# A change to a kernel

A Trainium2 kernel in raw Bass. Each change is traced through the code before it is run; then its result is given, and at the end why.

## The inputs

From the reference program:

~~~python
D_MODEL = 1024
BATCH = 1
SEQ = 512
DEPTH = 2
MEM_LEN = 256
D_FF = 2816
D_CONV = 512
CONV_WIDTH = 31
D_SGU = 512
SGU_GROUPS = 4
SGU_CHUNK = 128
SGU_GROUP_DIM = D_SGU // SGU_GROUPS
NSA_HEADS = 8
NSA_KV_GROUPS = 2
NSA_HEADS_PER_GROUP = NSA_HEADS // NSA_KV_GROUPS
NSA_HEAD_DIM = 64
CMP_LEN = 32
CMP_STRIDE = 16
SEL_BLOCK = 64
TOP_N = 16
WINDOW = 512
Q_BLOCK = 128
X_HEADS = 4
X_HEAD_DIM = 128
N_BRANCHES = 3
NEG_INF = -1e30
FORCE_SCORE = 1e4
EPS = 1e-6
COLS_CONV = 2 * D_CONV
COLS_SGU = 2 * D_SGU
COLS_Q = NSA_HEADS * NSA_HEAD_DIM
COLS_KV = 3 * 2 * NSA_KV_GROUPS * NSA_HEAD_DIM
COLS_NSA_GATE = NSA_HEADS * 3
COLS_MERGE = N_BRANCHES * D_MODEL
IN_COLS = COLS_CONV + COLS_SGU + COLS_Q + COLS_KV + COLS_NSA_GATE + COLS_MERGE
SPLITS = [COLS_CONV,
          COLS_CONV + COLS_SGU,
          COLS_CONV + COLS_SGU + COLS_Q,
          COLS_CONV + COLS_SGU + COLS_Q + COLS_KV,
          COLS_CONV + COLS_SGU + COLS_Q + COLS_KV + COLS_NSA_GATE]
~~~

The reference program's inputs, by name, type and shape:

~~~text
x: float32 [1, 512, 1024]
mem: float32 [1, 256, 1024]
norm_ffn1: float32 [2, 1024]
ffn1_wi: float32 [2, 1024, 5632]
ffn1_wo: float32 [2, 2816, 1024]
norm_mix: float32 [2, 1024]
w_in: float32 [2, 1024, 6424]
conv_w: float32 [2, 31, 512]
conv_b: float32 [2, 512]
conv_ln_g: float32 [2, 512]
conv_ln_b: float32 [2, 512]
conv_out: float32 [2, 512, 1024]
sgu_norm: float32 [2, 512]
sgu_ws: float32 [2, 4, 128, 128]
sgu_b: float32 [2, 4, 128]
sgu_out: float32 [2, 512, 1024]
nsa_q_norm: float32 [2, 64]
nsa_k_norm: float32 [2, 3, 64]
cmp_pe: float32 [2, 2, 32, 64]
cmp_w1: float32 [2, 2, 2048, 64]
cmp_w2: float32 [2, 2, 64, 64]
nsa_out: float32 [2, 512, 1024]
w_out: float32 [2, 1024, 1024]
norm_xattn: float32 [2, 1024]
mem_norm: float32 [2, 1024]
xq: float32 [2, 1024, 512]
xkv: float32 [2, 1024, 1024]
xq_norm: float32 [2, 128]
xk_norm: float32 [2, 128]
xo: float32 [2, 512, 1024]
norm_ffn2: float32 [2, 1024]
ffn2_wi: float32 [2, 1024, 5632]
ffn2_wo: float32 [2, 2816, 1024]
~~~

## The kernel

This version passes the check below. Parts that the changes do not touch are left out, as marked.

~~~python
from contextlib import ExitStack
import concourse.bass as bass
from concourse import mybir
F32 = mybir.dt.float32
F32R = mybir.dt.float32r
BF16 = mybir.dt.bfloat16
ALU = mybir.AluOpType
ACT = mybir.ActivationFunctionType
AX_X = mybir.AxisListType.X
P = 128
EPS = 1e-6
NEG = -1e30
def trunk(nc, x, mem, norm_ffn1, ffn1_wi, ffn1_wo, norm_mix, w_in, conv_w, conv_b, conv_ln_g,
# ... lines 14 to 16 left out
    _, T, D = x.shape
    L = norm_ffn1.shape[0]
    M = mem.shape[1]
    F = ffn1_wo.shape[1]
    CONV_W, DC = conv_w.shape[1:]
    GROUPS, CHUNK = sgu_b.shape[1:]
    DS = sgu_norm.shape[1]
    DH = nsa_q_norm.shape[1]
# ... lines 25 to 32 left out
    KD = D // P
    KB = DC // P
    TT = T // P
    FT = F // P
# ... lines 37 to 40 left out
    PAIRS = HEADS // KVG
    NG = 3 * HEADS
    slope = [2.0 ** (-8.0 * (h + 1) / HEADS) for h in range(HEADS)]
    CH = [8, 8, FT - 16]
    FFN = 2 * FT + 3 * KD
    U_MIX = FFN
    U_CONV = U_MIX
    U_KV = U_CONV + 8
# ... lines 49 to 51 left out
    U_NG = U_Q1 + 1
    U_QP2 = U_NG + 2
# ... lines 54 to 57 left out
    U_XO = U_XQ + 4
    U_F2 = U_XO + 4
    U = U_F2 + FFN
    assert U % 4 == 0
    ctx = ExitStack()
    with ctx:
        def sb(name, shape, dt=F32):
            return ctx.enter_context(nc.sbuf_tensor(name, shape, dt))
# ... lines 66 to 68 left out
        xT = sb("xT", [P, KD, T])
# ... lines 70 to 75 left out
        qT = sb("qT", [P, 4, T])
# ... lines 77 to 83 left out
        tmp3 = sb("tmp3", [P, 3, T])
# ... lines 85 to 100 left out
        bdon = sb("bdon", [P, P])
# ... lines 102 to 115 left out
        g8 = sb("g8", [P, PAIRS + 1])
        islope = sb("islope", [P, PAIRS])
# ... lines 118 to 124 stand in the diff
        cacc = convb[:, 4 * TP:4 * TP + 4 * T].rearrange("p (j t) -> p j t", j=4)
        HL = CMP_LEN // 2
# ... lines 127 to 133 left out
        xnat = big[:, :].rearrange("p (a d) -> p a d", a=TT)
        sil, sr, hb = tmp3[:, 0, :], tmp3[:, 1, :], tmp3[:, 2, :]
# ... lines 136 to 149 left out
        ctab = convb[:, 0:4 * P].rearrange("p (a c) -> p a c", a=4)
        G_F1, G_MIX, G_X, G_MEM, G_F2 = 0, 8, 16, 24, 32
# ... lines 152 to 155 left out
        pg = ctx.enter_context(nc.psum_tensor("pg", [P, 4, T], F32))
        pA = ctx.enter_context(nc.psum_tensor("pA", [P, 4, T], F32))
        pS, pT, pO = pA[:, 0:2, :], pA[:, 2, :], pA[:, 3, :]
# ... lines 159 to 169 left out
            c = COLS[s % TT]
            return [(b, k) for b in range(2) for k in range(c + 1)] + [(2, 0)]
# ... lines 172 to 179 stand in the diff
                order.append((i - 1, g))
                seq.append((i - 1, g))
            if i in EXTRA:
                order.append(EXTRA[i])
# ... lines 184 to 216 left out
        def sig(name, per_layer, lead=0):
            rises[name] = (per_layer, lead)
            return ctx.enter_context(nc.semaphore(name))
        def risen(s, layer, n):
            per_layer, lead = rises[s.name]
            return layer * per_layer + (lead + n)
# ... lines 223 to 226 left out
        evac = sig("evac", U, 8)
# ... lines 228 to 233 left out
        stat_rt = sig("stat_rt", 11)
# ... lines 235 to 241 stand in the diff
        cmp_act = sig("cmp_act", 1)
# ... lines 243 to 248 left out
        ng_in = sig("ng_in", 1)
        ng_sig = sig("ng_sig", 1)
# ... lines 251 to 257 left out
        sg_cp = sig("sg_cp", TT)
        sg_mm = sig("sg_mm", TT)
# ... lines 260 to 300 left out
        xo_l = sig("xo_l", 4)
# ... lines 302 to 319 stand in the diff
        pconst = ctx.enter_context(nc.semaphore("pconst"))
        block = ctx.enter_context(nc.Block())
# ... lines 322 to 325 left out
        def _(sp):
            for a in range(TT):
                sp.dma_start(xnat[:, a, :], x[0, a * P:(a + 1) * P, :]).then_inc(pro_ld, 16)
            def k_rows(w):
                return w.rearrange("(k p) c -> p k c", p=P)
            def unit(l, u, i, src, kt=KD):
                s = u % 2
                sp.wait_ge(split_l, risen(split_l, l, u - 1 + 4 * i))
                half = kt // 2
                for h in (1, 0):
                    sp.dma_start(raw[:, s, h * half:(h + 1) * half, :], src(h, half))\
                        .then_inc(landed[s], 16)
# ... lines 338 to 341 left out
            def at_col(w, c0, width=P):
                def src(h, half):
                    return k_rows(w)[:, h * half:(h + 1) * half, bass.ds(c0, width)]
                return src
# ... lines 346 to 351 stand in the diff
                for half in range(2):
                    r = slice(half * DH, (half + 1) * DH)
                    for i in range(2):
                        rows = cmp_w1[l][i].rearrange("(j d) e -> d j e", d=DH)
                        for x in range(2):
                            load_small(w1[i][x][r, :, :], rows[:, x * HL:(x + 1) * HL, :])
                        load_small(w2[r, i, :], cmp_w2[l][i])
            def ffn(l, u, wi, wo, before_last=None):
                ft = 0
                for ch, n in enumerate(CH):
                    if before_last and ch == len(CH) - 1:
                        before_last(l)
                    with sp.Fori(0, n // 2) as i:
                        for c in range(4):
                            a, b = divmod(c, 2)
                            c0 = i * (2 * P) + (b * F + (ft + a) * P)
                            unit(l, u + c, i, at_col(wi, c0))
                    u += 2 * n
                    rows_ = wo[ft * P:(ft + n) * P, :]
                    with sp.Fori(0, KD // 4) as i:
                        for c in range(4):
                            unit(l, u + c, i, at_col(rows_, i * (4 * P) + c * P), n)
                    u += KD
                    ft += n
            with sp.Fori(0, L) as l:
# ... lines 377 to 388 left out
                def pair_loads(u, j):
                    sp.wait_ge(split_l, risen(split_l, l, u - 1))
# ... lines 391 to 399 left out
                for i in range(2):
                    u = U_NG + i
                    sp.wait_ge(split_l, risen(split_l, l, u - 1))
# ... lines 403 to 414 left out
                for n in range(24):
# ... lines 416 to 418 left out
                    else:
                        sp.wait_ge(split_l, risen(split_l, l, u - 1))
# ... lines 421 to 427 left out
                    if n == 18:
                        sp.wait_ge(st_mm, risen(st_mm, l, NSTEP))
                        sp.dma_start(memn, mem[0].rearrange("(a p) d -> p a d", p=P))\
                            .then_inc(memld, 16)
                for u0, w, n in ((U_XKV, xkv[l], 8), (U_WO, w_out[l], 8), (U_XQ, xq[l], 4)):
                    with sp.Fori(0, n // 4) as i:
                        for c in range(4):
                            unit(l, u0 + c, i, at_col(w, i * (4 * P) + c * P))
# ... lines 436 to 439 left out
                for c in range(4):
                    unit(l, U_XO + c, 0, two_tiles(xo[l], 2 * c))
# ... lines 442 to 451 stand in the diff
            pool.sem_inc(split_l, risen(split_l, 0, 0))
            pool.memset(ident[:, :], 0.0)
            pool.memset(ones[:, :], 1.0)
            pool.memset(bdon[:, :], 0.0)
# ... lines 456 to 521 left out
        def _(pe):
            mm = pe.matmul
            def unit(l, u, i, kt, rh, rl, n=T, before=None, between=None):
                s = u % 4
                pe.wait_ge(split_l, risen(split_l, l, u + 1 + 4 * i))
                pe.wait_ge(evac, risen(evac, l, u - 3 + 4 * i))
                o = pg[:, s, 0:n]
                for k in range(kt):
                    if before:
                        before(k)
                    mm(o, wH[:, s, k, :], rh(k), start=(k == 0), stop=False)
                    if between:
                        between()
                    mm(o, wH[:, s, k, :], rl(k), start=False, stop=False)
                    if between:
                        between()
                    last = mm(o, wL[:, s, k, :], rh(k), start=False, stop=(k == kt - 1))
                    if k == kt - 1:
                        last.then_inc(unit_mm, 1)
                    if between:
                        between()
            def stat(l, s, weights, n=T):
                pe.wait_ge(stat_in, risen(stat_in, l, s + 1 if s < 6 else s))
                mm(pO[:, 0:n], weights[:, :], sacc[:, 0:n], start=True, stop=True)\
                    .then_inc(stat_mm, 1)
            def within(n, piece):
                done = [0]
                def between():
                    done[0] += 1
                    if done[0] == n:
                        piece()
                return between
            gH, gL = (lambda k: gxH[:, k, :]), (lambda k: gxL[:, k, :])
# ... lines 555 to 558 left out
            def ffn(l, u, f, n_norm, s_norm):
                ft = 0
                for ch, n in enumerate(CH):
                    first = 0
                    if ch == 0:
                        for c in range(4):
                            unit(l, u + c, 0, KD, gH, gL,
                                 before=norm_ready(l, n_norm) if c == 0 else None,
                                 between=within(14, lambda: stat(l, s_norm, ones))
                                 if c == 1 and s_norm else None)
                            if c == 1 and s_norm == 0:
                                stat(l, s_norm, ones)
                        first = 1
                    with pe.Fori(first, n // 2) as i:
                        for c in range(4):
                            unit(l, u + c, i, KD, gH, gL)
                    u += 2 * n
                    def hid(k):
                        pe.wait_ge(hid_l, risen(hid_l, l, f * FT + ft + k + 1))
# ... lines 578 to 583 stand in the diff
                return pe.transpose(dst, src, ident[0:k, 0:k])
# ... lines 585 to 587 left out
            for k in range(KD):
                if k >= 4:
                    pe.wait_ge(pro_cp, k - 4 + 1)
# ... lines 591 to 606 stand in the diff
                    pe.wait_ge(t_free, risen(t_free, l, n + 1))
                    pe.wait_ge(evac, risen(evac, l, U_KV + 4 + 2 * n))
# ... lines 609 to 618 stand in the diff
                for j in range(3, 8):
# ... lines 620 to 627 stand in the diff
                def cmp_ready(k):
# ... lines 629 to 632 left out
                unit(l, U_Q0, 0, KD, gH, gL, before=cmp_ready)
                for i in range(2):
                    for j in range(CMP_LEN):
                        for g in range(KVG):
                            r = slice(g * DH, (g + 1) * DH)
                            last = mm(pA[r, 2 + g, 32 * i:32 * i + NCMP],
# ... lines 639 to 659 left out
                for j in range(1, 8):
                    unit(l, U_SGU + j, 0, KD, gH, gL)
                    if j == 1:
                        stat(l, 4, bdon, NCMP)
                        v_rows(1)
                    if j == 2:
                        stat(l, 5, bdon)
                    if 3 <= j < 7:
                        v_squares(j - 3)
                unit(l, U_Q1, 0, KD, gH, gL)
                for i in range(2):
                    unit(l, U_NG + i, 0, 4, lambda k: gxH[:, 4 * i + k, :],
# ... lines 672 to 678 stand in the diff
                    last.then_inc(ng_tr, 1)
                def v_turned(c):
# ... lines 681 to 687 stand in the diff
                    for g in range(GROUPS):
                        last = turn(pT[:, g * P:(g + 1) * P], vG[:, g, c * P:(c + 1) * P])
                    last.then_inc(sg_tr, 1)
                def mixed(c):
                    pe.wait_ge(sg_cp, risen(sg_cp, l, c + 1))
                    if c == 0:
                        pe.wait_ge(stat_rt, risen(stat_rt, l, 8))
                    if c:
                        pe.wait_ge(sg_out, risen(sg_out, l, c))
                    for g in range(GROUPS):
                        last = mm(pO[:, g * P:(g + 1) * P], sq[:, c % 2, g * P:(g + 1) * P],
                                  wsT[:, g, :], start=True, stop=True)
                    last.then_inc(sg_mm, 1)
                def scores(key):
# ... lines 702 to 704 left out
                    if isinstance(key, str):
                        j = int(key[1:])
                        pe.wait_ge(q_ok, risen(q_ok, l, j + 1))
# ... lines 708 to 722 left out
                def t_bank(key):
# ... lines 724 to 726 left out
                    else:
                        pe.wait_ge(sg_cp, risen(sg_cp, l, TT))
# ... lines 729 to 776 left out
                def branch(n, between=None):
# ... lines 778 to 783 left out
                    unit(l, branch_unit_of(n), 0, KB, lambda k: hH[:, BR[br] + k, :],
                         lambda k: hL[:, BR[br] + k, :], before=ready if n % 8 == 0 else None,
                         between=between)
                def opening(p):
                    if p in (0, 3, 6, 10):
                        v_turned((0, 3, 6, 10).index(p))
                    if p in (5, 9, 12, 15):
# ... lines 791 to 797 stand in the diff
                    if p == 13:
                        scores((0, 1))
                def attention(i, p):
# ... lines 801 to 803 left out
                    elif i in EXTRA and p == 3 * EXTRA_AT[i]:
                        middle(EXTRA[i], {"q2": 8, "mean": 9, "var": 10, "q3": 11}[EXTRA[i]])
                    elif p in (1, 8):
                        if i < NS:
                            scores((i, p // 8))
                    elif p == 16:
# ... lines 810 to 813 left out
                def every(step, piece):
                    done = [0]
                    def between():
# ... lines 817 to 820 left out
                between = every(4, opening)
# ... lines 822 to 825 left out
                for i in range(1, NS + 1):
                    between = every(2, lambda p: attention(i, p))
# ... lines 828 to 845 left out
                def xv_turned(i):
                    pe.wait_ge(evac, risen(evac, l, U_XKV + 6 + 2 * i))
# ... lines 848 to 888 left out
                def x_scores(h):
# ... lines 890 to 893 left out
                    pe.wait_ge(evac, risen(evac, l, U_XQ + h + 1))
# ... lines 895 to 925 left out
                for j in range(4):
                    unit(l, U_XQ + j, 0, KD, lambda k: xnorm_tile(hH, gxH, k),
                         lambda k: xnorm_tile(hL, gxL, k),
                         before=norm_ready(l, 2) if j == 0 else None,
                         between=every(3, lambda p: beside_queries(j, p)))
                def xo_tile(m, ks):
                    s, at = (U_XO + m // 2) % 4, m % 2 * 4
                    o = pg[:, (U_XO + m) % 4, :]
                    if ks[0] == 0:
                        pe.wait_ge(split_l, risen(split_l, l, U_XO + m // 2 + 1))
                        if m < 4:
                            pe.wait_ge(evac, risen(evac, l, U_XO + m - 3))
# ... lines 938 to 962 left out
                    xo_tile(m, range(4))
# ... lines 964 to 977 stand in the diff
            def copy(o, i, **kw):
                return act.activation(o, i, ACT.Copy, **kw)
            def split(l, u, i=0):
                s, n = u % 2, rows_of(u)
                act.wait_ge(landed[s], risen(landed[s], l, 32 * (u // 2 + 1) + 64 * i))
                if u in (U_F2, U_F2 + 1):
                    act.wait_ge(xo_mm, risen(xo_mm, l, 2 * (u - U_F2) + 2))
                elif u == U_F2 + 2:
# ... lines 986 to 988 left out
                copy(wH[:, u % 4, 0:n, :], raw[:, s, 0:n, :]).then_inc(split_h, 1)
            def ahead(l, u, i=0):
                if u + 3 < U + 2:
                    assert made[0] == u + 3
                    made[0] += 1
# ... lines 994 to 1000 stand in the diff
                    elif u0 == U_XO:
                        act.wait_ge(evac, risen(evac, l, u0 + k - 3))
                    elif u0 is None:
                        act.wait_ge(pro_cp, k + 1)
                    else:
                        act.wait_ge(evac, risen(evac, l, u0 + k + 1))
                    copy(dst(k), xT[:, k, :], scale=col(gain + k)).then_inc(gx_h, 1)
                def square(k):
                    act.wait_ge(sq_used, risen(sq_used, l, KD * n + k - 1))
                    act.activation(sq[:, k % 2, :], xT[:, k, :], ACT.Square).then_inc(sq_done, 1)
                if u0 is None:
                    for k in range(KD):
                        high(k)
                for k in range(KD):
                    if u0 is not None:
                        if u0 == U_XO:
# ... lines 1017 to 1024 stand in the diff
                    for k in range(KD):
                        square(k)
            def root(l, s, dst, scale, n=T):
# ... lines 1028 to 1052 stand in the diff
                          (conv_ln_g, P_LG), (conv_ln_b, P_LB), (sgu_norm, P_SG),
                          (xq_norm, P_XQ), (xk_norm, P_XK)):
                n = g.shape[1] // P
                act.dma_start(ctab[at:at + n, 0:L, :], g.rearrange("l (a b) -> a l b", b=P))\
                  .then_inc(pro_par, 16)
            for half in range(2):
                cols = slice(half * DH, (half + 1) * DH)
                for g, at in ((nsa_q_norm.rearrange("l (a c) -> a l c", a=1), P_NQ),
                              (nsa_k_norm.rearrange("l a c -> a l c"), P_NK),
                              (cmp_pe.rearrange("l i a c -> i a l c")[0], P_PE),
# ... lines 1063 to 1072 stand in the diff
            act.wait_ge(par_in, 1)
            norm(0, 0, G_F1, gx_tile, None)
            with act.Fori(0, L) as l:
# ... lines 1076 to 1078 left out
                ffn(l, 0, (1, G_MIX, gx_tile))
                def conv_gate(j):
                    act.wait_ge(evac, risen(evac, l, U_CONV + 2 * j + 2))
                    act.activation(sil, tb[:, 1, :], ACT.Sigmoid).then_inc(conv_sig, 1)
                ahead(l, U_CONV)
                ahead(l, U_CONV + 1)
# ... lines 1085 to 1103 left out
                for j in range(8):
# ... lines 1105 to 1111 left out
                    act.wait_ge(evac, risen(evac, l, U_SGU + j + 1))
                    dst = vG[:, j, :] if j < 4 else uG[:, j - 4, :]
                    act.activation(dst, tb[:, j % 2, :], ACT.Gelu_apprx_tanh).then_inc(gelu, 1)
# ... lines 1115 to 1124 left out
                def v_out(c):
                    act.wait_ge(sg_tr, risen(sg_tr, l, c + 1))
                    if c >= 2:
                        act.wait_ge(sg_mm, risen(sg_mm, l, c - 1))
                    copy(sq[:, c % 2, :], pT).then_inc(sg_cp, 1)
                def merge_gate(n):
                    t = tb[:, n % 2, :]
                    act.wait_ge(evac, risen(evac, l, gate_unit(n) + 1))
# ... lines 1133 to 1156 left out
                def turned_out(s, g):
# ... lines 1158 to 1163 left out
                    copy(pt[0:rows, n % RING, 0:m], pT[0:rows, 0:m]).then_inc(st_out, 1)
                def pair_high(j):
                    if j == 0:
                        copy(hH[:, BR["C"], :], qT[:, 0, :]).then_inc(c_h, 1)
                        return
                    act.wait_ge(pv, risen(pv, l, GRP[last_group(TT * j + TT - 1)] + 1))
                    copy(hH[:, BR["C"] + j, :], pO).then_inc(c_h, 1)
# ... lines 1171 to 1180 stand in the diff
                v_out(3)
                ahead(l, gate_unit(0))
                exps(0, 0)
                ahead(l, gate_unit(1))
                exps(0, 1)
                act.wait_ge(sg_out, risen(sg_out, l, TT))
                for k in range(KB):
                    copy(hH[:, BR["B"] + k, :], uG[:, k, :]).then_inc(br_h, 1)
                weighted(0)
                merge_gate(0)
                for i in range(1, NS + 1):
                    n = len(groups(i - 1))
                    if i == 5:
                        act.wait_ge(pv, risen(pv, l, GRP[last_group(3)] + 1))
                        copy(qT[:, 0, :], pO).then_inc(o_st, 1)
# ... lines 1196 to 1216 left out
                    ahead(l, gate_unit(i + 1))
# ... lines 1218 to 1224 left out
                        turned_out(i - 1, g)
# ... lines 1226 to 1232 stand in the diff
                        for k in range(KB):
# ... lines 1234 to 1239 left out
                def merged_high(m):
# ... lines 1241 to 1243 left out
                    copy(merged_tile(hH, gxH, m), mrg[:, m, :]).then_inc(m_h, 1)
# ... lines 1245 to 1282 left out
                def x_square(h):
                    act.wait_ge(evac, risen(evac, l, U_XQ + h + 1))
                    if h >= 2:
                        act.wait_ge(xst_mm, risen(xst_mm, l, XSTEP["z", h - 2] + 1))
                    act.activation(sq[:, h % 2, :], qT[:, h, :], ACT.Square).then_inc(x_sq, 1)
# ... lines 1288 to 1299 left out
                def x_turned_out(h, a):
# ... lines 1301 to 1303 left out
                    copy(xpt[:, a, :], pT).then_inc(xst_out, 1)
                def x_high(h):
                    act.wait_ge(xpv, risen(xpv, l, h + 1))
                    copy(hH[:, h, :], pO).then_inc(xo_h, 1)
# ... lines 1308 to 1324 left out
                ahead(l, U_XO)
# ... lines 1326 to 1335 left out
                x_high(3)
# ... lines 1337 to 1350 stand in the diff
            def ready(l, u, i=0):
                dve.wait_ge(unit_mm, risen(unit_mm, l, u + 1 + 4 * i))
                return pg[:, u % 4, :]
            def scaled(dst, l, u, by=None):
                bank = ready(l, u)
                return TTt(dst, bank, rstd[:, :] if by is None else by, ALU.mult).then_inc(evac, 1)
            def stat_given(s):
                dve.drain().then_inc(stat_in, 1)
            def root_of(l, s, dst, n=T):
                dve.wait_ge(stat_rt, risen(stat_rt, l, mm_index(s) + 1))
                dve.reciprocal(dst[:, 0:n], dst[:, 0:n])
                dve.drain()
            def norm(l, n, dH, dL, gain, update, late=False):
# ... lines 1364 to 1395 left out
            def residual(l, u, by):
                def update(k):
                    bank = ready(l, u + k)
                    STT(xT[:, k, :], bank, by, xT[:, k, :], ALU.mult, ALU.add).then_inc(evac, 1)
                return update
            def ffn(l, u, f, last_norm):
                ft = 0
                for ch, n in enumerate(CH):
                    with dve.Fori(0, n // 2) as i:
                        for c in range(2):
                            hid = f * FT + ft + c + 1 + 2 * i
                            bank = ready(l, u + 2 * c, i)
                            TTt(tb[:, 0, :], bank, rstd[:, :], ALU.mult).then_inc(evac, 1)
                            dve.wait_ge(silu, risen(silu, l, hid))
                            TTt(sr, sil, rstd[:, :], ALU.mult)
                            dve.drain()
                            bank = ready(l, u + 2 * c + 1, i)
                            TTt(hb, bank, sr, ALU.mult).then_inc(evac, 1)
                            dve.wait_ge(hid_h, risen(hid_h, l, hid))
                            slot = bass.ds(i * 2 + c, 1)
                            flat = "p a t -> p (a t)"
                            TTt(hL[:, slot, :].rearrange(flat), hb,
                                hH[:, slot, :].rearrange(flat).bitcast(F32),
                                ALU.subtract).then_inc(hid_l, 1)
                    u += 2 * n
                    if ch == len(CH) - 1 and last_norm:
                        norm(l, *last_norm, residual(l, u, 0.5))
                    else:
                        for m in range(KD):
                            residual(l, u, 0.5)(m)
                    u += KD
                    ft += n
# ... lines 1428 to 1431 left out
            dve.memset(pall[:, L, :], 0.0)
# ... lines 1433 to 1440 stand in the diff
            def gains():
                TS(g8[:, 0:PAIRS], islope[:, :], col(P_NQ), None, ALU.mult)
# ... lines 1443 to 1464 stand in the diff
                    TTt(sacc[:, 0:n], src, src, ALU.mult)
                    stat_given(None)
                def normed(l, s, x_, g, n=T):
                    root_of(l, s, rv, n)
                    return STT(x_, x_, g, rv[:, 0:n], ALU.mult, ALU.mult)
                taps = [0] * KB
                inputs = []
                banks, held = [pA[:, 1, :], pA[:, 0, :]], {}
                def conv(count, last_held=False):
                    while count and any(taps[j] < CONV_W for j in inputs):
                        for j in [j for j in inputs if taps[j] < CONV_W][:2]:
                            k = taps[j]
                            if not count:
                                continue
                            o = held.get(j, cacc[:, j, :])
                            if k == 0 and banks:
                                held[j] = banks.pop()
                            if j in held and (k == CONV_W - 1 or last_held):
                                banks.append(held.pop(j))
                            to = held.get(j, cacc[:, j, :])
                            w = col(P_CW + j * CONV_W + k)
                            if k == 0:
                                TS(to, cin[:, j, 0:T], w, col(P_CB + j), ALU.mult, ALU.add)
                            else:
                                STT(to, cin[:, j, k:k + T], w, o, ALU.mult, ALU.add)
                            taps[j] += 1
                            count -= 1
                        dve.drain()
                    if last_held:
                        assert not held
                        banks.clear()
# ... lines 1496 to 1560 left out
                for j in range(2, 8):
# ... lines 1562 to 1572 left out
                    else:
                        conv(5)
                scaled(qT[:, 1, :], l, U_Q1)
                squares(qT[:, 1, :])
                conv(4)
                conv(len(held), True)
                dve.drain().then_inc(q_ok, 1)
                scaled(hb, l, U_NG)
                scaled(sr, l, U_NG + 1)
                dve.drain()
# ... lines 1583 to 1589 stand in the diff
                    TTt(uc, uc, t.rearrange("p (g t) -> p g t", g=4), ALU.mult)\
                        .then_inc(sg_out, 1)
# ... lines 1592 to 1655 left out
                def branch(n):
# ... lines 1657 to 1660 left out
                    STT(t, tb[:, n % 2, :], 1.0, bank, ALU.add, ALU.mult).then_inc(evac, 1)
# ... lines 1662 to 1673 left out
                def pair_low(j):
                    dve.wait_ge(c_h, risen(c_h, l, j + 1))
# ... lines 1676 to 1689 stand in the diff
                mixed(2)
                maxes(0, 1)
                mixed(3)
                dve.drain()
                weigh(0)
                low("B", 0)
# ... lines 1696 to 1703 stand in the diff
                        last = TS(sil, pT, -1.0 / DC, None, ALU.mult)
                    else:
                        last = TS(rv[:, :], pT, 1.0 / (DC if key == "var" else DH), EPS, ALU.mult,
                                  ALU.add)
                    last.then_inc(st_out, 1)
                def late_pair(j):
# ... lines 1710 to 1712 left out
                    STT(qT[:, j, :], qT[:, j, :], g8[:, j:j + 1], rv[:, :], ALU.mult, ALU.mult)
                    dve.drain().then_inc(q_ok, 1)
                def centred(k):
                    TTt(cacc[:, k, :], cacc[:, k, :], sil, ALU.add)
# ... lines 1717 to 1722 left out
                for i in range(1, NS + 1):
# ... lines 1724 to 1754 left out
                        centred(3)
# ... lines 1756 to 1762 stand in the diff
                        if i % TT == 0:
# ... lines 1764 to 1770 stand in the diff
                    if i == 1:
# ... lines 1772 to 1778 stand in the diff
                        conv(KB * CONV_W)
# ... lines 1780 to 1823 left out
                for h in range(8):
                    bank = ready(l, U_XKV + h)
                    dst = kx[:, h, :] if h < 4 else tb[:, (h - 4) // 2,
                                                       ((h - 4) % 2) * M:((h - 4) % 2 + 1) * M]
                    dve.tensor_copy(dst, bank[:, 0:M]).then_inc(evac, 1)
# ... lines 1829 to 1844 left out
                dve.tensor_copy(vx[:, :, 2:4, :],
                                pT.rearrange("p (a h c) -> p a h c", a=2, h=2)).then_inc(xv_cp, 1)
                norm(l, 2, lambda k: xnorm_tile(hH, gxH, k), lambda k: xnorm_tile(hL, gxL, k), G_X,
                     residual(l, U_WO, 0.5))
                def x_query(h):
                    bank = ready(l, U_XQ + h)
                    dve.tensor_copy(qT[:, h, :], bank).then_inc(evac, 1)
# ... lines 1852 to 1902 left out
                def xo_update(k):
# ... lines 1904 to 1907 left out
                    TTt(xT[:, k, :], pg[:, (U_XO + k) % 4, :], xT[:, k, :], ALU.add)\
                        .then_inc(xo_ev if k < 4 else evac, 1)
                norm(l, 3, gx_high, gx_low, G_F2, xo_update, True)
                root_of(l, 15, rstd)
# ... lines 1912 to 1923 stand in the diff
        'mem_norm', 'xq', 'xkv', 'xq_norm', 'xk_norm', 'xo', 'norm_ffn2', 'ffn2_wi', 'ffn2_wo']
# ... lines 1925 to 1941 left out
~~~

## The check

Each version is built for the chip and then run in the instruction-level simulator with its race detector on. The run must end, and the outputs must be finite and agree with the reference within bounds. A version can fail by a data race, a semaphore race, a deadlock, NaN or inf, wrong values, a read of memory that it has not written, or a refusal by the build. The simulator fills memory that was never written with NaN and refuses most reads of bytes that still belong to an earlier tile.

## Change 1, to the kernel above

~~~diff
--- before.py
+++ after.py
@@ -118,7 +118,8 @@
         mst = sb("mst", [P, 2])
         NP_ROWS = 126
         NPAR = NP_ROWS + 4 * CONV_W
-        pall = sb("pall", [P, L + 1, NPAR])
+        pall = sb("pall", [P, L + 1, NP_ROWS])
+        cwt = sb("cwt", [P, P])
         par = sb("par", [P, NPAR])
         TP = T + CONV_W - 1
         cin = convb[:, 0:4 * TP].rearrange("p (j t) -> p j t", j=4)
@@ -172,8 +173,8 @@
         def groups(s):
             n = len(entries(s))
             return [entries(s)[i:i + 2] for i in range(0, n, 2)]
-        EXTRA = {2: "q2", 4: "mean", 6: "var", 10: "q3"}
-        EXTRA_AT = {2: 3, 4: 4, 6: 5, 10: 3}
+        EXTRA = {3: "q2", 4: "mean", 6: "var", 10: "q3"}
+        EXTRA_AT = {3: 4, 4: 4, 6: 5, 10: 3}
         order, seq = [], []
         for i in range(1, NS + 1):
             for g in range(len(groups(i - 1))):
@@ -235,7 +236,7 @@
         silu = sig("silu", 2 * FT)
         hid_h = sig("hid_h", 2 * FT)
         hid_l = sig("hid_l", 2 * FT)
-        small = sig("small", 16 * 14)
+        small = sig("small", 16 * 18)
         memld = sig("memld", 16 * 1)
         blk_in = sig("blk_in", 1)
         cmp1 = sig("cmp1", 1)
@@ -302,18 +303,20 @@
         xo_mm = sig("xo_mm", 4)
         xo_ev = sig("xo_ev", 4)
         par_in = sig("par_in", 1)
+        cw_tr = sig("cw_tr", 1)
         q_ok = sig("q_ok", PAIRS)
         xk_ok = sig("xk_ok", 2)
         consts = ctx.enter_context(nc.semaphore("consts"))
         pro_ld = ctx.enter_context(nc.semaphore("pro_ld"))
         pro_par = ctx.enter_context(nc.semaphore("pro_par"))
-        pro_cw = ctx.enter_context(nc.semaphore("pro_cw"))
         pro_tr = ctx.enter_context(nc.semaphore("pro_tr"))
         pro_cp = ctx.enter_context(nc.semaphore("pro_cp"))
         fin_tr = ctx.enter_context(nc.semaphore("fin_tr"))
+        fin0_tr = sig("fin0_tr", 1)
+        fin0_cp = sig("fin0_cp", 1)
         fin_act = ctx.enter_context(nc.semaphore("fin_act"))
         fin_dve = ctx.enter_context(nc.semaphore("fin_dve"))
-        FIN = (fin_act, fin_act, fin_act, fin_dve, fin_act, fin_dve, fin_act, fin_dve)
+        FIN = (fin_act, fin_act, fin_dve, fin_act)
         def fin_count(n):
             return FIN[:n + 1].count(FIN[n])
         stored = ctx.enter_context(nc.semaphore("stored"))
@@ -346,6 +349,9 @@
             def small_loads(l):
                 def load_small(dst, src):
                     sp.dma_start(dst, src).then_inc(small, 16)
+                for j in range(4):
+                    load_small(cwt[j * CONV_W:(j + 1) * CONV_W, :],
+                               conv_w[l, :, j * P:(j + 1) * P])
                 load_small(wsn[:, :, :], sgu_ws[l].rearrange("g t s -> t g s"))
                 load_small(bbc[:, :, :].rearrange("p g t -> p (g t)"),
                            sgu_b[l].rearrange("g t -> (g t)").partition_broadcast(P))
@@ -442,10 +448,14 @@
                 ffn(l, U_F2, wi2, wo2)
             for u in range(2):
                 unit(L, u, 0, cols_of(ffn1_wi[0], u * P))
-            for n in range(2 * TT):
-                a, cols = n // 2, slice(n % 2 * T, (n % 2 + 1) * T)
-                sp.wait_ge(FIN[n], fin_count(n))
-                sp.dma_start(out[0, a * P:(a + 1) * P, cols], xnat[:, a, cols]).then_inc(stored, 16)
+            sp.wait_ge(fin0_cp, risen(fin0_cp, L, 0))
+            for hf in range(2):
+                for a in range(TT):
+                    cols = slice(hf * T, (hf + 1) * T)
+                    if hf:
+                        sp.wait_ge(FIN[a], fin_count(a))
+                    sp.dma_start(out[0, a * P:(a + 1) * P, cols], xnat[:, a, cols])\
+                      .then_inc(stored, 16)
             sp.wait_ge(stored, 16 * 2 * TT)
         @block.gpsimd
         def _(pool):
@@ -578,6 +588,13 @@
                     for m in range(KD):
                         unit(l, u + m, 0, n, lambda k: hH[:, k, :], lambda k: hL[:, k, :],
                              before=hid if m == 0 else None)
+                        if f == 1 and ch == len(CH) - 1 and m == 5:
+                            pe.wait_ge(evac, risen(evac, l, u + 4))
+                            for a in range(TT):
+                                for k in range(4):
+                                    last = turn(pA[:, a, k * P:(k + 1) * P],
+                                                xT[:, k, a * P:(a + 1) * P])
+                            last.then_inc(fin0_tr, 1)
                     u += KD
                     ft += n
             def turn(dst, src, k=P):
@@ -591,16 +608,11 @@
                 for a in range(TT):
                     last = turn(pg[:, k % 4, a * P:(a + 1) * P], xnat[:, a, k * P:(k + 1) * P])
                 last.then_inc(pro_tr, 1)
-                if k == 5:
+                if k == 4:
                     pe.wait_ge(pro_par, 16 * (11 + 8))
                     for l in range(L):
                         last = turn(pT[:, l * P:l * P + NP_ROWS], ctab[0:NP_ROWS, l, :], NP_ROWS)
                     last.then_inc(pro_tr, 1)
-            pe.wait_ge(pro_cw, 16 * 4)
-            for l in range(L):
-                last = turn(pA[:, 0, l * P:l * P + 4 * CONV_W],
-                            ctab[0:4 * CONV_W, L + l, :], 4 * CONV_W)
-            last.then_inc(pro_tr, 1)
             with pe.Fori(0, L) as l:
                 ffn(l, 0, 0, 0, 0)
                 def v_rows(n):
@@ -609,10 +621,11 @@
                     for a in range(TT):
                         last = turn(pT[:, a * P:(a + 1) * P], tb[:, n, a * P:(a + 1) * P])
                     last.then_inc(v_tr, 1)
+                pe.wait_ge(small, risen(small, l, 16 * 18))
+                turn(pA[:, 0, 0:4 * CONV_W], cwt[0:4 * CONV_W, :], 4 * CONV_W).then_inc(cw_tr, 1)
                 unit(l, U_CONV, 0, KD, gH, gL, before=norm_ready(l, 1))
                 unit(l, U_CONV + 1, 0, KD, gH, gL)
                 unit(l, U_CONV + 2, 0, KD, gH, gL, between=within(6, lambda: stat(l, 1, ones)))
-                pe.wait_ge(small, risen(small, l, 224))
                 for g in range(GROUPS):
                     last = turn(pT[:, g * P:(g + 1) * P], wsn[:, g, :])
                 last.then_inc(ws_tr, 1)
@@ -620,8 +633,7 @@
                     unit(l, U_CONV + j, 0, KD, gH, gL)
                 for j in range(4):
                     unit(l, U_KV + j, 0, KD, gH, gL)
-                stat(l, 2, bdon)
-                unit(l, U_KV + 4, 0, KD, gH, gL)
+                unit(l, U_KV + 4, 0, KD, gH, gL, between=within(6, lambda: stat(l, 2, bdon)))
                 v_rows(0)
                 unit(l, U_KV + 5, 0, KD, gH, gL)
                 stat(l, 3, bdon)
@@ -672,7 +684,7 @@
                          lambda k: gxL[:, 4 * i + k, :])
                 stat(l, 7, bdon)
                 def gates_turned():
-                    pe.wait_ge(sg_cp, risen(sg_cp, l, 2))
+                    pe.wait_ge(sg_cp, risen(sg_cp, l, 3))
                     pe.wait_ge(ng_sig, risen(ng_sig, l, 1))
                     for a in range(TT):
                         last = turn(pT[:, a * P:(a + 1) * P], hb[:, a * P:(a + 1) * P])
@@ -681,7 +693,7 @@
                     if c == 0:
                         pe.wait_ge(vn, risen(vn, l, 1))
                         pe.wait_ge(t_free, risen(t_free, l, 3))
-                    elif c == 2:
+                    elif c == 3:
                         pe.wait_ge(t_free, risen(t_free, l, 4))
                     else:
                         pe.wait_ge(sg_cp, risen(sg_cp, l, c))
@@ -791,7 +803,7 @@
                         mixed((5, 9, 12, 15).index(p))
                     if p == 2:
                         scores("c0")
-                    if p == 4:
+                    if p == 7:
                         gates_turned()
                     if p == 8:
                         scores((0, 0))
@@ -964,14 +976,9 @@
                 ffn(l, U_F2, 1, 3, 15)
             pe.wait_ge(evac, risen(evac, L, 0))
             for a in range(TT):
-                for hf in range(2):
-                    n = 2 * a + hf
-                    if n >= 4:
-                        pe.wait_ge(FIN[n - 4], fin_count(n - 4))
-                    for k in range(4):
-                        last = turn(pg[:, n % 4, k * P:(k + 1) * P],
-                                    xT[:, 4 * hf + k, a * P:(a + 1) * P])
-                    last.then_inc(fin_tr, 1)
+                for k in range(4):
+                    last = turn(pg[:, a, k * P:(k + 1) * P], xT[:, 4 + k, a * P:(a + 1) * P])
+                last.then_inc(fin_tr, 1)
         @block.scalar
         def _(act):
             made = [0]
@@ -994,7 +1001,7 @@
                     split(l, u + 3, i)
             def gx_tile(k):
                 return gxH[:, k, :]
-            def norm(l, n, gain, dst, u0, late=False):
+            def norm(l, n, gain, dst, u0, late=False, lead=0):
                 def high(k):
                     if u0 == U_XO and k < 4:
                         act.wait_ge(xo_ev, risen(xo_ev, l, k + 1))
@@ -1017,8 +1024,13 @@
                             if k == 6:
                                 ahead(l, U_XO + 3)
                         else:
-                            ahead(l, u0 + k)
+                            ahead(l, u0 + k + lead)
                         high(k)
+                        if n == 4 and k == 6:
+                            act.wait_ge(fin0_tr, risen(fin0_tr, l, 1))
+                            for a in range(TT):
+                                last = copy(xnat[:, a, 0:T], pA[:, a, :])
+                            last.then_inc(fin0_cp, 1)
                     if not late:
                         square(k)
                 if late:
@@ -1028,25 +1040,25 @@
                 act.wait_ge(stat_mm, risen(stat_mm, l, mm_index(s) + 1))
                 act.activation(dst[:, 0:n], pO[:, 0:n], ACT.Sqrt, bias=eps[:, 0:1],
                                scale=scale).then_inc(stat_rt, 1)
-            def ffn(l, u, last_norm):
+            def ffn(l, u, last_norm, lead=0):
                 for ch, n in enumerate(CH):
                     start = made[0]
                     with act.Fori(0, n // 2) as i:
                         for c in range(2):
-                            ahead(l, u + 2 * c, i)
+                            ahead(l, u + 2 * c + lead, i)
                             act.wait_ge(evac, risen(evac, l, u + 2 * c + 1 + 4 * i))
                             act.activation(sil, tb[:, 0, :], ACT.Silu).then_inc(silu, 1)
-                            ahead(l, u + 2 * c + 1, i)
+                            ahead(l, u + 2 * c + 1 + lead, i)
                             act.wait_ge(evac, risen(evac, l, u + 2 * c + 2 + 4 * i))
                             copy(hH[:, bass.ds(i * 2 + c, 1), :].rearrange("p a t -> p (a t)"),
                                  hb).then_inc(hid_h, 1)
                     made[0] = start + 2 * n
                     u += 2 * n
                     if ch == len(CH) - 1 and last_norm:
-                        norm(l, *last_norm, u)
+                        norm(l, *last_norm, u, lead=lead)
                     else:
                         for m in range(KD):
-                            ahead(l, u + m)
+                            ahead(l, u + m + lead)
                     u += KD
             for g, at in ((norm_ffn1, G_F1), (norm_mix, G_MIX), (norm_xattn, G_X),
                           (mem_norm, G_MEM), (norm_ffn2, G_F2), (conv_b, P_CB),
@@ -1063,10 +1075,6 @@
                               (cmp_pe.rearrange("l i a c -> i a l c")[1], P_PE + CMP_LEN)):
                     n = g.shape[0]
                     act.dma_start(ctab[at:at + n, 0:L, cols], g).then_inc(pro_par, 16)
-            for j in range(4):
-                act.dma_start(ctab[j * CONV_W:(j + 1) * CONV_W, L:2 * L, :],
-                              conv_w[:, :, j * P:(j + 1) * P].rearrange("l k c -> k l c"))\
-                   .then_inc(pro_cw, 16)
             act.wait_ge(consts, 1)
             split(0, 0)
             split(0, 1)
@@ -1171,10 +1179,10 @@
                 def conv_high(k):
                     copy(hH[:, BR["A"] + k, :], cacc[:, k, :]).then_inc(br_h, 1)
                 v_out(0)
+                ahead(l, U_QP2)
+                v_out(1)
                 act.wait_ge(ng_in, risen(ng_in, l, 1))
                 act.activation(hb, sr, ACT.Tanh, scale=0.5).then_inc(ng_sig, 1)
-                ahead(l, U_QP2)
-                v_out(1)
                 ahead(l, U_QP2 + 1)
                 v_out(2)
                 exps_c(0)
@@ -1226,7 +1234,7 @@
                     if i < NS:
                         weighted(i)
                     merge_gate(i)
-                    if i in (2, 6, 10):
+                    if i in (3, 6, 10):
                         act.wait_ge(st_out, risen(st_out, l, STEP[EXTRA[i]] + 1))
                         act.activation(rv[:, :], rv[:, :], ACT.Sqrt).then_inc(mid_rt, 1)
                     if i == 7:
@@ -1337,14 +1345,14 @@
                 ahead(l, U_XO + 1)
                 ahead(l, U_XO + 2)
                 norm(l, 3, G_F2, gx_tile, U_XO, True)
+                ahead(l, U_F2)
                 root(l, 15, rstd, 1.0 / D)
                 act.wait_ge(par_in, risen(par_in, l, 2))
-                ffn(l, U_F2, (4, G_F1, gx_tile))
-            for n in range(2 * TT):
-                if FIN[n] is fin_act:
-                    a, hf = divmod(n, 2)
-                    act.wait_ge(fin_tr, n + 1)
-                    copy(xnat[:, a, hf * T:(hf + 1) * T], pg[:, n % 4, :]).then_inc(fin_act, 1)
+                ffn(l, U_F2, (4, G_F1, gx_tile), 1)
+            for a in range(TT):
+                if FIN[a] is fin_act:
+                    act.wait_ge(fin_tr, a + 1)
+                    copy(xnat[:, a, T:2 * T], pg[:, a, :]).then_inc(fin_act, 1)
         @block.vector
         def _(dve):
             TTt, TS, STT = dve.tensor_tensor, dve.tensor_scalar, dve.scalar_tensor_tensor
@@ -1433,8 +1441,8 @@
             dve.sem_inc(sq_used, risen(sq_used, 0, 0))
             dve.wait_ge(consts, 1)
             for k in range(KD):
-                dve.wait_ge(pro_tr, k + 1 if k < 6 else k + 2)
-                if k == 6:
+                dve.wait_ge(pro_tr, k + 1 if k < 5 else k + 2)
+                if k == 5:
                     dve.tensor_copy(par[:, 0:NP_ROWS], pT[:, 0:NP_ROWS]).then_inc(par_in, 1)
                 dve.tensor_copy(xT[:, k, :], pg[:, k % 4, :]).then_inc(pro_cp, 1)
             dve.drain().then_inc(evac, risen(evac, 0, 0))
@@ -1443,22 +1451,20 @@
                 TS(g8[:, PAIRS:PAIRS + 1], col(P_XQ), col(P_XK), float(XDH) ** -0.5, ALU.mult,
                    ALU.mult)
             def par_of(n):
-                dve.tensor_copy(par[:, :], pall[:, bass.ds(n, 1), :]
+                dve.tensor_copy(par[:, 0:NP_ROWS], pall[:, bass.ds(n, 1), :]
                                 .rearrange("p a c -> p (a c)")).then_inc(par_in, 1)
                 dve.drain()
                 gains()
             norm(0, 0, gx_high, gx_low, G_F1, None)
-            dve.wait_ge(pro_tr, KD + 2)
-            dve.tensor_copy(par[:, NP_ROWS:NPAR], pA[:, 0, 0:4 * CONV_W])
             for l in range(1, L):
-                dve.tensor_copy(pall[:, l, 0:NP_ROWS], pT[:, l * P:l * P + NP_ROWS])
-                dve.tensor_copy(pall[:, l, NP_ROWS:NPAR],
-                                pA[:, 0, l * P:l * P + 4 * CONV_W])
+                dve.tensor_copy(pall[:, l, :], pT[:, l * P:l * P + NP_ROWS])
             gains()
             dve.drain()
             with dve.Fori(0, L) as l:
                 root_of(l, 0, rstd)
                 ffn(l, 0, 0, (1, gx_high, gx_low, G_MIX))
+                dve.wait_ge(cw_tr, risen(cw_tr, l, 1))
+                dve.tensor_copy(par[:, NP_ROWS:NPAR], pA[:, 0, 0:4 * CONV_W])
                 root_of(l, 1, rstd)
                 def squares(src, n=T):
                     dve.drain()
@@ -1583,7 +1589,7 @@
                 TTt(sr, sr, hb, ALU.add).then_inc(ng_in, 1)
                 def mixed(c):
                     dve.wait_ge(sg_mm, risen(sg_mm, l, c + 1))
-                    t = (hb, sr)[c % 2]
+                    t = (sil, sr)[c % 2]
                     TTt(t, pO, bbc[:, :, :].rearrange("p g t -> p (g t)"), ALU.add)
                     dve.drain()
                     uc = uG[:, :, c * P:(c + 1) * P]
@@ -1676,14 +1682,14 @@
                     TTt(hL[:, BR["C"] + j, :], qT[:, 0, :] if j == 0 else pO,
                         hH[:, BR["C"] + j, :].bitcast(F32), ALU.subtract).then_inc(c_l, 1)
                 maxes_c(0)
+                mixed(0)
+                scaled(qT[:, 2, :], l, U_QP2)
                 dve.wait_ge(ng_tr, risen(ng_tr, l, 1))
                 TS(gates[:, :, :], pT[:, :].rearrange("p (a c) -> p a c", a=4)[:, :, 0:NG], 0.5,
                    0.5, ALU.mult, ALU.add)
                 dve.drain()
                 cmp0 = gates[:, 0, 0:NG:3]
                 TS(cmp0, cmp0, valid[:, 0:1], None, ALU.mult).then_inc(t_free, 1)
-                mixed(0)
-                scaled(qT[:, 2, :], l, U_QP2)
                 maxes(0, 0)
                 mixed(1)
                 scaled(qT[:, 3, :], l, U_QP2 + 1)
@@ -1696,8 +1702,6 @@
                 dve.wait_ge(gelu, risen(gelu, l, 8))
                 gate(0)
                 weigh_c(0)
-                normed(l, 7, qT[:, 1, :], g8[:, 1:2])
-                dve.drain().then_inc(q_ok, 1)
                 def middle_out(key):
                     dve.wait_ge(st_mm, risen(st_mm, l, STEP[key] + 1))
                     if key == "mean":
@@ -1756,7 +1760,9 @@
                     if i == 6:
                         squared(3)
                         stat_given(None)
-                    if i in (2, 10):
+                    if 1 <= i <= 3:
+                        conv(2)
+                    if i == 10:
                         middle_out(EXTRA[i])
                     if i < NS:
                         weigh(i)
@@ -1764,7 +1770,7 @@
                             weigh_c(i // TT)
                         if i % TT == TT - 1 and i // TT + 1 < PAIRS:
                             maxes_c(i // TT + 1)
-                    if i in (4, 6):
+                    if i in (3, 4, 6):
                         middle_out(EXTRA[i])
                     if i == 8:
                         low("A", 4, (2, 3))
@@ -1772,7 +1778,8 @@
                         squares(qT[:, 2, :])
                         conv(4)
                     if i == 2:
-                        conv(4)
+                        normed(l, 7, qT[:, 1, :], g8[:, 1:2])
+                        dve.drain().then_inc(q_ok, 1)
                     if i == 4:
                         late_pair(2)
                     if i == 3:
@@ -1912,12 +1919,10 @@
                 par_of(l + 1)
                 ffn(l, U_F2, 1, (4, gx_high, gx_low, G_F1))
                 dve.drain()
-            for n in range(2 * TT):
-                if FIN[n] is fin_dve:
-                    a, hf = divmod(n, 2)
-                    dve.wait_ge(fin_tr, n + 1)
-                    dve.tensor_copy(xnat[:, a, hf * T:(hf + 1) * T], pg[:, n % 4, :])\
-                       .then_inc(fin_dve, 1)
+            for a in range(TT):
+                if FIN[a] is fin_dve:
+                    dve.wait_ge(fin_tr, a + 1)
+                    dve.tensor_copy(xnat[:, a, T:2 * T], pg[:, a, :]).then_inc(fin_dve, 1)
 _INS = ['x', 'mem', 'norm_ffn1', 'ffn1_wi', 'ffn1_wo', 'norm_mix', 'w_in', 'conv_w', 'conv_b',
         'conv_ln_g', 'conv_ln_b', 'conv_out', 'sgu_norm', 'sgu_ws', 'sgu_b', 'sgu_out',
         'nsa_q_norm', 'nsa_k_norm', 'cmp_pe', 'cmp_w1', 'cmp_w2', 'nsa_out', 'w_out', 'norm_xattn',
~~~

### Trace

1. Hunks in order.
- `pall` narrows to `NP_ROWS`; `cwt` [P,P] is new.
- `EXTRA` moves "q2" from i=2 to i=3, `EXTRA_AT` 3 to 4.
- `small` per layer 224 to 288; `cw_tr`, `fin0_tr`, `fin0_cp` are new; `pro_cw` goes; `FIN` shrinks to four.
- sp: four `cwt` loads in `small_loads`; the final stores are reordered.
- pe: first-half final transposes into `pA` at m==5; parameter transpose at k==4; per-layer `cwt` turn into `pA[:,0]`; stat 2 inside U_KV+4; `gates_turned` at p==7; `v_turned` waits; four final turns.
- act: `lead` in norm and ffn, copy into `xnat` at k==6, `v_out(1)` before the tanh, sqrt at i=3, `ahead(l, U_F2)` hoisted.
- dve: `pro_tr` counts; conv weights from `pA[:,0]`; `sil` replaces `hb` in `mixed`; gate evacuation after `mixed(0)`; `normed(7)` at i==2; conv counts; `FIN` copies.

2. Space and shapes. `pall` was 3*250*4 = 3000 bytes for L=2 and becomes 1512; `cwt` adds 512. The total falls. `par_of` copies 126 columns to 126 columns.

3. Prologue counts. PE raises `pro_tr` to 5 at k=4, 6 for the parameter turn, 7 at k=5, 9 at k=7. DVE waits k+1 for k<5 and k+2 after: 5 at k=4, 7 at k=5, 9 at k=7. At k=5 the value 7 covers the parameter turn, so the `par` copy is ordered. `pro_par` has 11 + 2*4 DMAs, the value waited for.

4. Conv weights. Four DMAs fill rows 0..30, 31..61, 62..92, 93..123 of `cwt`, and the turn reads 0:124. Small loads were 14 and are 18, so 16*18 = 288 is the full count; every queued DMA must land. The Trainium skill's DMA page says only the full increment proves landing, which this wait takes. Any other wait on `small` is left out. Can the next layer's load overwrite `cwt` before PE reads it? The SP queue passes `split_l` waits for later units, and those splits follow later PE units on reused `wH` slots (the exact guard is left out); the loads stand before the last FFN chunk, far behind.
DVE waits `cw_tr`, copies to `par[:, 126:250]`, then `root_of(l, 1, rstd)` drains before any conv tap. PE's next writes to `pA[:,0]` follow DVE's conv use. Closed on printed lines.

5. Early final half. At m==5 PE waits `evac` u+4, which counts units u..u+3, hence updates of `xT[0..3]`. Turns fill all four `pA` banks. `root(15)` read `pO` earlier, and DVE's first evacuations come after `stat_rt`, so PE's wait orders that. Does ACT deadlock? At k=6 it has passed `high(6)`, needing unit u+6, which PE issues after the turns; `fin0_tr` reaches l+1 already. The next PE write to bank 3 is stat 0 of the next layer. It waits `stat_in`, which needs the squares ACT issues after these copies; the copies precede them in ACT's FIFO. `xnat` lies in `big`; its other views are left out, so overlap with live FFN data cannot be tested.

6. Stores. sp waits `fin0_cp` at L, the total after L layers. `fin_count` gives 1, 2, 1, 3. ACT and DVE wait `fin_tr` a+1. Stores total 8, matching 16*2*TT. PE's wait on `evac` L,0 frees all four `pg` banks.

7. `lead`. `ahead(l, U_F2)` makes U_F2+3; the FFN then starts at `ahead(U_F2+1)`, making U_F2+4, so the assertion on `made` holds. Each call splits into the slot of the unit now being computed, for which PE needs nothing that ACT issues after the call. At the tail, k=5 makes U+1; k=6 and k=7 fail `u + 3 < U + 2` and do nothing. Closed.

8. Opening, bank `pT`. Order: v0 (p0), v1 (p3, `sg_cp` 1), v2 (p6, `sg_cp` 2), gates (p7, `sg_cp` 3), v3 (p10, `t_free` 4). Each writer waits for the previous reader. For a cycle: ACT's `v_out(2)` needs `sg_tr` 3 (p6) and `sg_mm` 1 (p5), both before p7. DVE needs `sg_mm` 1, then unit U_QP2, which holds p0..p5, then `ng_tr` at p7. `mixed(1)` at p9 waits `sg_out` 1, given already. No cycle.

9. Scratch. ACT reads `sr` and writes `hb` while `mixed(0)` now runs; `mixed(0)` uses `sil`, so neither is touched. `mixed(1)` writes `sr` after `ng_tr`, which follows `ng_sig` and so the tanh. `mixed(2)` reuses `sil` on the same queue with drains between. "mean" writes `sil` only at i=4.

10. Stat 2 inside U_KV+4. It previously came before that unit, so its input cannot depend on it. It writes `pO`, another bank from the open `pg` group. The PSUM page limits `first_mm` clearing to its own bank, so the group survives.

11. `rv` and `sacc`. `normed(7)` at i==2 reads the root in `rv`; "q2" writes `rv` at i==3, later on DVE. ACT's sqrt follows `st_out`, and `late_pair(2)` comes at i==4. The q2 squares sit in `sacc` from i=1; DVE's printed i==3 block stands after `middle_out("q2")`, which waits `st_mm`, so reuse at i==3 is ordered. Pair 1 scores need `q_ok` 2, now given at DVE's i==2. `maxes_c(1)` runs at i=3, and PE's issue point for c1 is left out.

12. "q2" order. `order` puts q2 after all groups of s=2; PE issues it at p==12. That agrees if s=2 has at most four groups. `COLS` and the attention head are left out, so the group count cannot be formed. In the old table i=4 also uses 4.

13. Conv. The i==1 call of 4 stays, i=1..3 add 2 each, and `conv(KB * CONV_W)` still flushes the rest. `banks` was cleared before the loop, so `cacc` is the target.

14. Weighing. No printed line yields a fault. The riskiest new access is PE's write of all four `pA` banks at m==5, closed by the `evac` wait before it and by stat 0's `stat_in` wait after. Left-out points include q2's group count, c1's issue point, `big`'s aliases, the guard on reused `wH` slots and any other `small` waits. The forecast is a pass.

Verdict before the run: it passes the check (chance of passing: 72 in 100).

### Result

The version passed the check. It also gave the right result on a Trainium2 chip.

## Why change 1 passed

A near version failed with a data race:

~~~text
RaceCondition: Single-core race (core 0)
WRITE(tmp3) without proper synchronization with prior op WRITE(tmp3) which is Activation instruction #222, but this WRITE is only synchronized with Activation instructions through #219.
Prior Instruction I-10142 : ACT Activation wait:S[ng_in]>=R[Activation_tmp_10004] out=[dt.float32@tmp3_set+1024:[[1536, 128], [1, 512]]] in=[dt.float32@tmp3_set+512:[[1536, 128], [1, 512]], 0, 0.5, 0] func=ActivationFunctionType.Tanh  update:S[ng_sig]++1
[cut]
~~~

From that version to this one:

~~~diff
--- before.py
+++ after.py
@@ -175,5 +175,5 @@
             return [entries(s)[i:i + 2] for i in range(0, n, 2)]
         EXTRA = {3: "q2", 4: "mean", 6: "var", 10: "q3"}
-        EXTRA_AT = {3: 3, 4: 4, 6: 5, 10: 3}
+        EXTRA_AT = {3: 4, 4: 4, 6: 5, 10: 3}
         order, seq = [], []
         for i in range(1, NS + 1):
@@ -1590,5 +1590,5 @@
                 def mixed(c):
                     dve.wait_ge(sg_mm, risen(sg_mm, l, c + 1))
-                    t = (hb, sr)[c % 2]
+                    t = (sil, sr)[c % 2]
                     TTt(t, pO, bbc[:, :, :].rearrange("p g t -> p (g t)"), ALU.add)
                     dve.drain()
@@ -1763,5 +1763,5 @@
                     if 1 <= i <= 3:
                         conv(2)
-                    if i in (3, 10):
+                    if i == 10:
                         middle_out(EXTRA[i])
                     if i < NS:
@@ -1771,5 +1771,5 @@
                         if i % TT == TT - 1 and i // TT + 1 < PAIRS:
                             maxes_c(i // TT + 1)
-                    if i in (4, 6):
+                    if i in (3, 4, 6):
                         middle_out(EXTRA[i])
                     if i == 8:
~~~

The tightest spot is the scratch tile in DVE's `mixed`. The change moves `mixed(0)` and `scaled(qT[:, 2, :], l, U_QP2)` ahead of `dve.wait_ge(ng_tr, ...)`. ACT's tanh, `act.activation(hb, sr, ACT.Tanh, scale=0.5)`, now follows `v_out(1)`, and before `ng_tr` nothing printed makes DVE wait for it. `mixed(0)` waits only for `sg_mm` 1, whose matmul needs `sg_cp` 1, that is `v_out(0)`.

`t = (sil, sr)[c % 2]` keeps it right: `mixed(0)` writes `sil`, while the tanh reads `sr` and writes `hb`. `mixed(1)` does write `sr`, but after the `ng_tr` wait; PE raises `ng_tr` behind its `ng_sig` wait, so the tanh has finished.

The near version had `t = (hb, sr)[c % 2]`. Its message names prior instruction I-10142, the Tanh that waits on `ng_in` and raises `ng_sig`, with output at `tmp3_set+1024`, which is `hb = tmp3[:, 2, :]`; the input at +512 is `sr`. The second write is cut off; by elimination it is the `TTt(t, pO, ...)` of `mixed(0)`, the only write of `hb` that the change puts ahead of the `ng_tr` wait and that the near diff removes. It was ordered only through Activation #219, short of the tanh at #222. The rule, a write needs proper synchronization with another engine's earlier write of the same bytes, comes from the message. The q2 edits in the near diff do not touch this pair.

The trace in hindsight. The forecast was right. Step 9 decided it: "`mixed(0)` uses `sil`, so neither is touched", and `mixed(1)` follows `ng_tr`. Step 14 ranked another place riskiest, PE's write of the four `pA` banks, though the near fault lay in step 9's lines.
Step 4's "`root_of(l, 1, rstd)` drains before any conv tap" is borne out by the `dve.drain()` printed in `root_of`.
Steps 4, 5, 11 and 12 rested on left-out lines: the `wH` and `cwt` reuse guard, the aliases of `big`, the issue point of c1 and the group count of s=2. The pass settles these doubts for this version, in the simulator and in one chip result.

To carry over. When a change moves a consumer on one engine ahead of a semaphore wait, list every scratch tile it writes and check that another engine's earlier read or write of that tile is still ordered by a remaining wait.
